# A change to a kernel

A Trainium2 kernel in Tile for eight cores. Each change is traced through the code before it is run; then its result is given, and at the end why.

## The inputs

From the reference program:

~~~python
D_MODEL = 2048
BATCH = 1
SEQ = 256
DEPTH = 2
HEAD_DIM = 128
ATTN_HEADS = 12
ATTN_WIDTH = ATTN_HEADS * HEAD_DIM
DILATION_PATTERNS = ((128, 1), (512, 4), (2048, 16))
ATTN_BLOCK = 128
CONV_WIDTH = 1536
CONV_KERNEL = 3
RET_HEADS = 12
RET_HEAD_DIM = 128
RET_WIDTH = RET_HEADS * RET_HEAD_DIM
RET_CHUNK = 128
ROPE_BASE = 10000.0
NORM_EPS = 1e-6
IN_WIDTHS = (ATTN_WIDTH, ATTN_WIDTH, ATTN_WIDTH, ATTN_WIDTH,
             CONV_WIDTH, CONV_WIDTH, CONV_WIDTH, CONV_WIDTH,
             RET_WIDTH, RET_WIDTH, RET_WIDTH, RET_WIDTH,
             D_MODEL, D_MODEL, D_MODEL)
N_IN = sum(IN_WIDTHS)
kernel_name = "hybrid_dilated_conv_retention_gated_merge"
_drawn_inputs = setup_float32
def setup_float32(seed: int = 0) -> dict:
    key = jax.random.key(0)
    ks = jax.random.split(key, 11)
    f32 = jnp.float32
    x = jax.random.normal(ks[0], (BATCH, SEQ, D_MODEL), f32)
    pre_norm_g = 1.0 + 0.1 * jax.random.normal(ks[1], (DEPTH, D_MODEL), f32)
    post_norm_g = 1.0 + 0.1 * jax.random.normal(ks[2], (DEPTH, D_MODEL), f32)
    w_in = jax.random.normal(ks[3], (DEPTH, D_MODEL, N_IN), f32) * (D_MODEL ** -0.5)
    conv_w = jax.random.normal(ks[4], (DEPTH, CONV_KERNEL, CONV_WIDTH), f32) * (CONV_KERNEL ** -0.5)
    conv_b = 0.02 * jax.random.normal(ks[5], (DEPTH, CONV_WIDTH), f32)
    w_branch_a = jax.random.normal(ks[6], (DEPTH, ATTN_WIDTH, D_MODEL), f32) * (ATTN_WIDTH ** -0.5)
    w_branch_c = jax.random.normal(ks[7], (DEPTH, CONV_WIDTH, D_MODEL), f32) * (CONV_WIDTH ** -0.5)
    w_branch_r = jax.random.normal(ks[8], (DEPTH, RET_WIDTH, D_MODEL), f32) * (RET_WIDTH ** -0.5)
    w_out = jax.random.normal(ks[9], (DEPTH, D_MODEL, D_MODEL), f32) * (D_MODEL ** -0.5)
    return {"x": x, "pre_norm_g": pre_norm_g, "post_norm_g": post_norm_g, "w_in": w_in,
            "conv_w": conv_w, "conv_b": conv_b, "w_branch_a": w_branch_a,
            "w_branch_c": w_branch_c, "w_branch_r": w_branch_r, "w_out": w_out}
def setup_float32(seed=0):
    import zlib
    import numpy as np
    out = dict(_drawn_inputs(seed))
    spreads = {}
    factors = {'conv_b': 3.398}
    for name, (base, spread) in spreads.items():
        noise = np.random.default_rng([zlib.crc32(name.encode()), seed]).standard_normal(out[name].shape)
        drawn = base * np.exp(spread * noise) if base else spread * noise
        out[name] = __import__('jax').numpy.asarray(drawn.astype(out[name].dtype))
    for name, factor in factors.items():
        out[name] = (out[name] * factor).astype(out[name].dtype)
    return out
def setup_inputs():
    return {k: jnp.asarray(v).astype(jnp.bfloat16) for k, v in setup_float32(0).items()}
~~~

## The kernel

This version passes the check below. Parts that the changes do not touch are left out, as marked.

~~~python
import math
import numpy as np
import ml_dtypes
import concourse.bass as bass
from concourse import mybir
BF = mybir.dt.bfloat16
F32 = mybir.dt.float32
ACT = mybir.ActivationFunctionType
ALU = mybir.AluOpType
AX = mybir.AxisListType
D = 2048
S = 256
KT = 16
EPS = 1e-6
AHEAD = 4608
NBUF = 13
SCALE = 128 ** -0.5
def input_shard_spec():
    ax = ("core_a", "core_b", "hbm")
    return {
        "post_norm_g": (None, ax),
        "conv_w": (None, None, ("core_a", "core_b")),
        "conv_b": (None, ("core_a", "core_b")),
        "w_branch_a": (None, None, ax),
        "w_branch_c": (None, None, ax),
        "w_branch_r": (None, None, ax),
        "w_out": (None, None, ax),
    }
# ... lines 29 to 36 left out
    def blk(m):
        return np.concatenate([m[0:128, 0:128], m[128:256, 0:128]], axis=1)
# ... lines 39 to 64 left out
def kernel(tc, ins, outs):
    nc = tc.nc
    v, sc, te, gp, sy = nc.vector, nc.scalar, nc.tensor, nc.gpsimd, nc.sync
    GROUPS = [list(range(8))]
# ... lines 69 to 81 left out
    with contextlib.ExitStack() as es:
        cst = es.enter_context(tc.sbuf_pool(name="cst", bufs=1))
        wp = es.enter_context(tc.sbuf_pool(name="wp", bufs=1))
        wk = es.enter_context(tc.sbuf_pool(name="wk", bufs=2))
# ... lines 86 to 88 left out
        xtm = cst.tile([128, 2, D], BF, name="xtm", tag="ryo", bufs=1)
        ident = cst.tile([128, 128], BF, name="ident")
        prow = cst.tile([64, 128], BF, name="prow")
        wz_ = cst.tile([128, 512], BF, name="wz0", tag="sc0", bufs=1)
        v.memset(ident[:], 0.0)
        v.memset(wz_[:], 0.0)
        gp.affine_select(out=ident[:], in_=ident[:], compare_op=ALU.not_equal, fill=1.0, base=0, pattern=[[-1, 128]], channel_multiplier=1)
        sc.dma_start(out=prow[0:32, :], in_=ins["pre_norm_g"].rearrange("l (k p) -> (l k) p", p=128))
        v.memset(prow[32:64, :], 0.0)
        wps = st.tile([128, 512], F32, name="st")
        for _ in range(5):
            te.matmul(wps[:], lhsT=wz_[:, 0:128], rhs=wz_[:], start=True, stop=True)
        def load_x(q):
            for h in range(2):
                (sc if q == 0 and h == 1 else sy).dma_start(out=xtm[:, h, q * 1024:(q + 1) * 1024],
                             in_=x[0, h * 128:(h + 1) * 128, q * 1024:(q + 1) * 1024])
# ... lines 105 to 107 left out
        SYNC = mybir.DependencyInfo(mybir.DependencyClass.Sync, mybir.DependencyReason.DATA)
        def wdma(dst, src):
# ... lines 110 to 112 left out
            for prev, n in reversed(big):
                total += n
                if total >= AHEAD:
                    tc.add_manual_dep(d.ins, prev.ins.name, SYNC, reason="depth")
                    break
            if big:
                tc.add_manual_dep(d.ins, big[-1][0].ins.name,
# ... lines 120 to 125 left out
        def hold(d, after):
            tc.add_manual_dep(d.ins, after.ins.name, SYNC, reason="hold")
        gates_ = []
        def wtile(shape):
            return wp.tile(shape, BF, name="w", tag="w", bufs=NBUF)
        class Sec:
            def __init__(self, tiles, per):
                self.tiles, self.per = tiles, per
            def k(self, k, sl):
                return self.tiles[k // self.per][:, k % self.per, sl]
        def load_sec(l, off, mid=None):
            ts = []
            for q in range(2):
                t = wtile([128, 8, 384])
                for j in range(2):
                    k0 = q * 8 + j * 4
                    wdma(t[:, j * 4:j * 4 + 4, :], wv_in[l][:, k0:k0 + 4, bass.ds(off, 384)])
                ts.append(t)
                if q == 0 and mid is not None:
                    mid()
            return Sec(ts, 8)
        def load_heads(l, i, mid=None):
            return load_sec(l, hb + 1536 * i, mid)
        def load_gates(l):
            ex = wtile([128, 3, 4, 256])
            ts = []
            for i in range(3):
                src = wv_in[l][:, :, bass.ds(pid * 256 + (18432 + 2048 * i), 256)]
                t = wtile([128, 12, 256])
                for j in range(2):
                    wdma(t[:, j * 6:j * 6 + 6, :], src[:, j * 6:j * 6 + 6, :])
                wdma(ex[:, i], src[:, 12:16, :])
                ts.append(t)
            return lambda i, k, sl: ts[i][:, k, sl] if k < 12 else ex[:, i, k - 12, sl]
        def load_branch(name, l):
            src = ins[name][l].rearrange("(t p) n -> p t n", p=128)
            t = wtile([128, 12, 256])
            for j in range(2):
                wdma(t[:, j * 6:j * 6 + 6, :], src[:, j * 6:j * 6 + 6, :])
            return t
        def load_out(l):
            src = ins["w_out"][l].rearrange("(k p) n -> p k n", p=128)
            t0, t1 = wtile([128, 12, 256]), wtile([128, 4, 256])
            for j in range(2):
                wdma(t0[:, j * 6:j * 6 + 6, :], src[:, j * 6:j * 6 + 6, :])
            wdma(t1[:], src[:, 12:16, :])
            return Sec([t0, t1], 12)
        def half_sec(off, q, l=0, after=None):
            t = wtile([128, 8, 384])
            for j in range(2):
                k0 = q * 8 + j * 4
                if j == 0 and after is not None:
                    hold_on.append(after)
                wdma(t[:, j * 4:j * 4 + 4, :], wv_in[l][:, k0:k0 + 4, bass.ds(off, 384)])
            return t
# ... lines 181 to 184 left out
        cs = cst.tile([128, 2, 256], F32, name="cs")
        sy.dma_start(out=cs[0:64, 0, :], in_=cs_t[bass.ds(typ, 1), 0:64].rearrange("o p t -> p (o t)"))
        sy.dma_start(out=cs[64:128, 1, :], in_=cs_t[bass.ds(typ, 1), 64:128].rearrange("o p t -> p (o t)"))
        fl = cst.tile([128, 8], F32, name="fl")
        gp.dma_start(out=fl[:], in_=fl_t[bass.ds(pid_g, 1)].rearrange("o p t -> p (o t)"))
        gp.dma_start(out=prow[32:36, :], in_=ins["post_norm_g"].rearrange("l (k p) -> (l k) p", p=128))
        gp.dma_start(out=prow[36:54, :], in_=ins["conv_w"].rearrange("l k (b c) -> (l k b) c", c=128))
        gp.dma_start(out=prow[54:60, :], in_=ins["conv_b"].rearrange("l (b c) -> (l b) c", c=128))
        gp.dma_start(out=prow[60:62, :], in_=ins["pre_norm_g"][1, bass.ds(pid_g * 256, 256)].rearrange("(u c) -> u c", c=128))
        grow = cst.tile([1, 256], BF, name="grow")
        gp.dma_start(out=grow[:], in_=ins["post_norm_g"][1:2, :])
        ones = cst.tile([128, 128], BF, name="ones")
        v.memset(ones[:], 1.0)
        nhalf = cst.tile([128, 8], F32, name="nhalf")
        v.memset(nhalf[:], -0.5)
        wrm = cst.tile([128, 1], F32, name="wrm")
        sc.activation(wrm[:], nhalf[:, 0:1], ACT.Tanh, scale=0.5)
        def rpow(dst, src, n):
            gp.tensor_tensor(out=dst, in0=src, in1=nhalf[:, 0:n], op=ALU.pow)
        xT = cst.tile([128, KT, S], BF, name="xT", tag="xT", bufs=1)
        hT = cst.tile([128, KT, S], BF, name="hT")
        ssx = cst.tile([128, 2], F32, name="ssx")
        def rb_diag(r):
            dg = wk.tile([128, 128], BF, name="dg")
            v.tensor_scalar_mul(dg[:], ident[:], r)
            return dg
        def rb_mm(dg):
            rp = st.tile([128, 128], F32, name="st")
            te.matmul(rp[:], lhsT=ones[:], rhs=dg[:], start=True, stop=True)
            return rp
        def row_bcast(r):
            rp = rb_mm(rb_diag(r))
            rb = wk.tile([128, 1, 128], BF, name="rb")
            sc.copy(rb[:, 0, :], rp[:])
            return rb
        xg = cst.tile([128, KT, S], BF, name="xg", tag="rc", bufs=1)
        ssq4 = cst.tile([128, 4], F32, name="ssq4")
        def bk(ap, n, w):
            return ap.rearrange("p (k o) -> p k o", o=1).to_broadcast([128, n, w])
        qb = [acc.tile([128, 1, S], F32, name="acc") for s in range(3)]
        kb = []
        def qk0(c, parts):
            if c == 0 and not kb:
                kb.extend(sm.tile([128, 1, S], F32, name="sm") for s in range(3))
            for qi, s_ in parts:
                banks, wt = ((qb, wq), (kb, wkk))[qi]
                for s in s_:
                    for k in range(c * 8, c * 8 + 8):
                        te.matmul(banks[s][:, 0, :], lhsT=wt.k(k, slice(s * 128, (s + 1) * 128)),
                                  rhs=xg[:, k, :], start=(k == 0), stop=(k == KT - 1))
        def square(h, q):
            junk = cst.tile([128, 1024], BF, name="junk", tag="rh", bufs=1)
            return sc.activation(junk[:], xtm[:, h, q * 1024:(q + 1) * 1024], ACT.Square, accum_out=ssq4[:, 2 * h + q:2 * h + q + 1])
        tps, second = {}, {}
        def xpose(g, h):
            if g == 3:
                tp = tps[3, h] = second[h][:, 4:8, :]
            elif g == 2:
                second[h] = st.tile([128, 8, 128], BF, name="st") if h else acc.tile([128, 8, 128], BF, name="acc")
                tp = tps[2, h] = second[h][:, 0:4, :]
            else:
                tp = tps[g, h] = (acc.tile([128, 4, 128], BF, name="acc") if g and h else sm.tile([128, 4, 128], BF, name="sm"))[:]
            for k in range(4):
                kk = g * 4 + k
                te.transpose(tp[:, k, :], xtm[:, h, kk * 128:(kk + 1) * 128], ident[:])
        def xsl(t, g, h):
            return t[:, g * 4:g * 4 + 4, h * 128:(h + 1) * 128]
        def to_xT(g, h):
            sc.copy(xsl(xT, g, h), tps[g, h])
        def to_xg(g, h, src):
            v.tensor_tensor(xsl(xg, g, h), src, bk(pg[:, g * 4:g * 4 + 4], 4, 128), ALU.mult)
        csR = cst.tile([128, 2, S], F32, name="csR")
        def norm0(h):
            v.tensor_add(ssx[:, h:h + 1], ssq4[:, 2 * h:2 * h + 1], ssq4[:, 2 * h + 1:2 * h + 2])
            rv = wk.tile([128, 2], F32, name="rv")
            v.tensor_scalar(rv[:, 0:1], ssx[:, h:h + 1], 1.0 / D, EPS, ALU.mult, ALU.add)
            rpow(rv[:, 1:2], rv[:, 0:1], 1)
            return rb_diag(rv[:, 1:2])
        def norm0_apply(h, rp):
            hs = slice(h * 128, (h + 1) * 128)
            rb = wk.tile([128, 1, 128], BF, name="rb")
            sc.copy(rb[:, 0, :], rp[:])
            for c in range(2):
                v.tensor_tensor(csR[:, c, hs], cs[:, c, hs], rb[:, 0, :], ALU.mult)
            for g in range(4):
                v.tensor_tensor(xsl(hT, g, h), xsl(xg, g, h), rb[:, 0:1, :].to_broadcast([128, 4, 128]), ALU.mult)
        ET = mybir.EngineType
        with tc.manual_schedule(engines={ET.PE, ET.DVE, ET.Activation, ET.Pool}):
            xpose(0, 0)
            pps = st.tile([128, 32], BF, name="st")
            te.transpose(pps[:], prow[0:32, :], ident[0:32, 0:32])
            pg = cst.tile([128, 32], F32, name="pg")
# ... lines 277 to 281 left out
            for k in range(4, 8):
                sc.activation(xg[:, k, 0:128], tps[1, 0][:, k - 4, :], ACT.Copy, scale=pg[:, k:k + 1])
            to_xg(0, 1, tps[0, 1])
            to_xg(1, 1, tps[1, 1])
            for g in range(2):
                for h in range(2):
                    to_xT(g, h)
            square(0, 0)
            square(1, 0)
            qk0(0, ((0, (0, 1, 2)), (1, (0,))))
            xpose(2, 0)
# ... lines 293 to 298 left out
            xpose(3, 1)
            square(0, 1)
            square(1, 1)
            for g in (2, 3):
                to_xg(g, 1, tps[g, 1])
# ... lines 304 to 306 left out
            dg1 = norm0(1)
            gp.tensor_copy(cs[64:128, 0, :], cs[0:64, 0, :])
            gp.tensor_scalar(cs[0:64, 1, :], cs[64:128, 1, :], -1.0, None, ALU.mult)
            qk0(0, ((1, (2,)),))
            qk0(1, ((0, (0, 1)),))
# ... lines 312 to 315 left out
        r2t = cst.tile([128, 2], F32, name="r2t")
        og2 = cst.tile([128, 2, 2], BF, name="og2")
        R2b = cst.tile([128, S], BF, name="R2b")
        par = cst.tile([128, 64], F32, name="par")
        cpar = cst.tile([128, 24], F32, name="cpar")
        gbc = cst.tile([128, 256], F32, name="gbc")
        xTo = cst.tile([128, 2, S], BF, name="xTo")
        x2o = cst.tile([128, 2, 256], BF, name="x2o")
        xow = cst.tile([128, 2, 256], BF, name="xow")
        cb = cst.tile([128, 384], F32, name="cb")
        dm = cst.tile([128, 3, 384], BF, name="dm")
        epc = cst.tile([128, 3], F32, name="epc")
        pgg = cst.tile([128, 4], F32, name="pgg")
        def load_tables():
            sy.dma_start(out=cb[:, 0:256], in_=cb_t[bass.ds(typ, 1)].rearrange("o p t -> p (o t)"))
            sy.dma_start(out=dm[:, :, 0:256], in_=dm_t[bass.ds(pid, 1)].rearrange("o p s t -> p (o s) t"))
            gp.tensor_copy(cb[:, 256:384], cb[:, 0:128])
            gp.tensor_copy(dm[:, :, 256:384], dm[:, :, 0:128])
            gp.tensor_copy(xow[:], xtm[:, :, bass.ds(pid_g * 256, 256)])
        def setup_params():
            pps2 = st.tile([128, 64], BF, name="st")
# ... lines 337 to 339 left out
            for l in range(2):
                v.tensor_scalar(cpar[:, l * 9 + 6:l * 9 + 9], cpar[:, l * 9 + 6:l * 9 + 9], fl[:, 5:6], None, ALU.add)
            for u in range(2):
                v.tensor_scalar(pgg[:, 2 * u:2 * u + 1], par[:, 32 + u:33 + u], D ** 0.5, None, ALU.mult)
# ... lines 344 to 349 left out
        def scale_residual():
            for g in range(4):
                ks = slice(g * 4, (g + 1) * 4)
                gp.tensor_tensor(xT[:, ks, :], xT[:, ks, :], bk(par[:, 16 + g * 4:20 + g * 4], 4, S), ALU.mult)
        def setup_residual():
            gps = st.tile([128, 256], F32, name="st")
            te.matmul(gps[:], lhsT=ones[0:1, :], rhs=grow[:], start=True, stop=True)
            v.tensor_scalar(gbc[:], gps[:], D ** 0.5, None, ALU.mult)
            tpo = sm.tile([128, 2, S], BF, name="sm")
            for h in range(2):
                for u in range(2):
                    te.transpose(tpo[:, u, h * 128:(h + 1) * 128], xow[:, h, u * 128:(u + 1) * 128], ident[:])
            v.tensor_copy(xTo[:], tpo[:])
        def rotary(bank, cos, sin, dst, n, w):
            t1 = wk.tile([128, 384], BF, name="rt1")
            t2 = wk.tile([128, 384], BF, name="rt2")
            a = t1[:, 0:n * w].rearrange("p (n w) -> p n w", n=n)
            b = t2[:, 0:n * w].rearrange("p (n w) -> p n w", n=n)
            v.tensor_tensor(a, bank, cos.to_broadcast([128, n, w]), ALU.mult)
            v.tensor_tensor(b[0:64], bank[64:128], sin[64:128].to_broadcast([64, n, w]), ALU.mult)
            v.tensor_tensor(b[64:128], bank[0:64], sin[0:64].to_broadcast([64, n, w]), ALU.mult)
            v.tensor_add(dst, a, b)
        def silu2(dst, src, n):
            th = wk.tile([128, 512], BF, name="th")
            t_ = th[:, 0:n]
            sc.activation(t_, src, ACT.Tanh, scale=0.5)
            v.scalar_tensor_tensor(dst, t_, 1.0, src, ALU.add, ALU.mult)
        HS = [slice(0, 128), slice(128, 256)]
        class L:
            pass
        def alloc_heads(l):
            o = L()
            o.qk = wk.tile([128, 2, 3, S], BF, name="qkt", bufs=1)
            o.vt = wk.tile([128, 2, 384], BF, name="vt", bufs=1)
            o.sz = wk.tile([128, 3, S], BF, name="sz", bufs=1)
            return o
        def v_mm(wvv, h, ks, vp=None):
            vp = vp or acc.tile([128, 384], F32, name="acc")
            for k in ks:
                te.matmul(vp[:], lhsT=hT[:, k, HS[h]], rhs=wvv.k(k, slice(0, 384)), start=(k == 0), stop=(k == KT - 1))
            return vp
        def v_post(o, vp, h, rs=None):
            if rs is None:
                sc.copy(o.vt[:, h, :], vp[:])
            else:
                sc.activation(o.vt[:, h, :], vp[:], ACT.Copy, scale=rs)
        def v_half(o, wvv, h, rs=None):
            v_post(o, v_mm(wvv, h, range(KT)), h, rs)
        last_mm = [None]
        def qk_mm(wts, h, ss=(0, 1, 2), banks=None):
            banks = banks or [acc.tile([128, 3, 128], F32, name="acc") for _ in wts]
            def mm(i, s, ks):
                for k in ks:
                    last_mm[0] = te.matmul(banks[i][:, s, :], lhsT=wts[i].k(k, slice(s * 128, (s + 1) * 128)), rhs=hT[:, k, HS[h]],
                                           start=(k == 0), stop=(k == KT - 1))
            if 0 in ss:
# ... lines 406 to 413 left out
        def qk_post(o, banks, h, i0=0):
            for i, bank in enumerate(banks):
                rotary(bank[:], csR[:, 0:1, HS[h]], csR[:, 1:2, HS[h]], o.qk[:, i0 + i, :, HS[h]], 3, 128)
        def z_mm(wz, h, bank=None, ss=range(3)):
            bank = bank or acc.tile([128, 3, 128], F32, name="acc")
            for s in ss:
                for k in range(KT):
                    te.matmul(bank[:, s, :], lhsT=wz.k(k, slice(s * 128, (s + 1) * 128)), rhs=hT[:, k, HS[h]],
                              start=(k == 0), stop=(k == KT - 1))
            return bank
        def z_post(o, bank, h):
            zs = wk.tile([128, 3, 128], BF, name="zs")
            v.tensor_tensor(zs[:], bank[:], R2b[:, HS[h]].rearrange("p (o t) -> p o t", o=1).to_broadcast([128, 3, 128]), ALU.mult)
            z_act(o, zs, h)
        def z_mm3(wz, zb, ks, ss=(0, 1, 2)):
            for s in ss:
                for k in ks:
                    te.matmul(zb[s][:, 0, :], lhsT=wz.k(k, slice(s * 128, (s + 1) * 128)), rhs=hT[:, k, HS[0]],
                              start=(k == 0), stop=(k == KT - 1))
        def z_act(o, zs, h):
            th = wk.tile([128, 512], BF, name="th")
            t3 = th[:, 0:384].rearrange("p (s t) -> p s t", s=3)
            sc.activation(t3, zs[:], ACT.Tanh, scale=0.5)
            v.scalar_tensor_tensor(o.sz[:, :, HS[h]], t3, 1.0, zs[:], ALU.add, ALU.mult)
        def heads(o):
            oh = wk.tile([128, 3, S], BF, name="oh", bufs=1)
            R3 = range(3)
            n3 = lambda nm, shp, dt: [wk.tile(shp, dt, name=nm, tag=nm, bufs=3) for _ in R3]
            sps = []
            for s in R3:
                q_, k_ = o.qk[:, 0, s, :], o.qk[:, 1, s, :]
                sp = sm.tile([128, 384], F32, name="sm")
                te.matmul(sp[:, 0:128], lhsT=q_[:, 0:128], rhs=k_[:, 0:128], start=True, stop=True)
                te.matmul(sp[:, 128:384], lhsT=q_[:, 128:256], rhs=k_[:, 0:256], start=True, stop=True)
                sps.append(sp)
            tt, sd, mx, nm = n3("tt", [128, 384], F32), n3("sd", [128, 384], BF), n3("mx", [128, 2], F32), n3("nm", [128, 2], F32)
            ex, ls, pT = n3("ex", [128, 384], BF), n3("ls", [128, 2], F32), n3("pT", [128, 384], BF)
            pm = sd
            for s in R3:
# ... lines 453 to 456 left out
                v.tensor_tensor(sd[s][:], sps[s][:], dm[:, s, :], ALU.mult)
                sc.activation(ex[s][:, 0:128], tt[s][:, 0:128], ACT.Exp, bias=nm[s][:, 0:1], scale=SCALE, accum_out=ls[s][:, 0:1])
                sc.activation(ex[s][:, 128:384], tt[s][:, 128:384], ACT.Exp, bias=nm[s][:, 1:2], scale=SCALE, accum_out=ls[s][:, 1:2])
            for s in R3:
                v.scalar_tensor_tensor(pm[s][:], ex[s][:], fl[:, 0:1], sd[s][:], ALU.mult, ALU.add)
                tp = sm.tile([128, 384], BF, name="sm")
                for b in range(3):
# ... lines 464 to 466 left out
            for s in R3:
                op = sm.tile([128, 2, 128], F32, name="sm")
                vs = slice(s * 128, (s + 1) * 128)
                te.matmul(op[:, 0, :], lhsT=pT[s][:, 0:128], rhs=o.vt[:, 0, vs], start=True, stop=True)
                te.matmul(op[:, 1, :], lhsT=pT[s][:, 128:256], rhs=o.vt[:, 0, vs], start=True, stop=False)
                te.matmul(op[:, 1, :], lhsT=pT[s][:, 256:384], rhs=o.vt[:, 1, vs], start=False, stop=True)
                ops.append(op)
                ssq = wk.tile([128, 2], F32, name="ssq", bufs=3)
                jk = wk.tile([128, 2, 128], BF, name="jk")
                for h in range(2):
                    sc.activation(jk[:, h, :], op[:, h, :], ACT.Square, accum_out=ssq[:, h:h + 1])
                v1 = wk.tile([128, 2], F32, name="v1", bufs=3)
                v2 = wk.tile([128, 2], F32, name="v2", bufs=3)
                v3 = wk.tile([128, 2], F32, name="v3", bufs=3)
                rr = wk.tile([128, 2], F32, name="rr", bufs=3)
                v.scalar_tensor_tensor(v1[:], ls[s][:], fl[:, 0:1], ls[s][:], ALU.mult, ALU.mult)
                v.tensor_scalar(v2[:], ssq[:], fl[:, 1:2], fl[:, 2:3], ALU.mult, ALU.add)
                v.tensor_add(v3[:], v1[:], v2[:])
                rpow(rr[:], v3[:], 2)
                rrs.append(rr)
            otps = []
            for s in R3:
                on = wk.tile([128, 2, 128], BF, name="on", bufs=3)
                for h in range(2):
                    sc.activation(on[:, h, :], ops[s][:, h, :], ACT.Copy, scale=rrs[s][:, h:h + 1])
                otp = sm.tile([128, 2, 128], BF, name="sm")
                for h in range(2):
                    te.transpose(otp[:, h, :], on[:, h, :], ident[:])
                ot = wk.tile([128, 256], BF, name="ot", bufs=3)
                sc.activation(ot[:], otp[:].rearrange("p h t -> p (h t)"), ACT.Copy, scale=0.5)
                otps.append(ot)
            def finish():
                for s in R3:
                    v.tensor_tensor(oh[:, s, :], otps[s][:], o.sz[:, s, :], ALU.mult)
                return oh
            return finish
        last_oc = [None]
        def conv(l, ws1, ws2, rs=None):
            oc = wk.tile([128, 8, 3, 32], BF, name="oc", bufs=1)
            for b in range(3):
                bank = acc.tile([128, 2, S], F32, name="acc")
                for i, wt in enumerate((ws1, ws2)):
                    for k in range(KT):
                        te.matmul(bank[:, i, :], lhsT=wt.k(k, slice(b * 128, (b + 1) * 128)), rhs=hT[:, k, :],
                                  start=(k == 0), stop=(k == KT - 1))
                if rs is not None:
                    src = wk.tile([128, 2, S], BF, name="csc", bufs=2)
                    v.tensor_tensor(src[:], bank[:], rs.to_broadcast([128, 2, S]), ALU.mult)
                else:
                    src = bank
                th = wk.tile([128, S], BF, name="cth", tag="cth", bufs=2)
                sc.activation(th[:], src[:, 1, :], ACT.Tanh, scale=0.5)
                gt = wk.tile([128, S], BF, name="cgt", tag="cgt", bufs=2)
                sc.activation(gt[:], th[:], ACT.Identity, scale=fl[:, 6:7], bias=fl[:, 7:8])
                m_ = wk.tile([128, S], BF, name="cm", tag="cm", bufs=2)
                v.tensor_tensor(m_[:], src[:, 1, :], gt[:], ALU.mult)
                cu = wk.tile([128, S + 2], F32, name="cu", bufs=2)
                v.memset(cu[:, 0:2], 0.0)
                v.tensor_tensor(cu[:, 2:S + 2], src[:, 0, :], m_[:], ALU.mult)
                def tap(k):
                    return cpar[:, l * 9 + k * 3 + b:l * 9 + k * 3 + b + 1]
                y1 = wk.tile([128, S], F32, name="y1", tag="cy", bufs=2)
                sc.activation(y1[:], cu[:, 2:S + 2], ACT.Identity, scale=tap(2), bias=cpar[:, 18 + l * 3 + b:19 + l * 3 + b])
                y2 = wk.tile([128, S], F32, name="y2", tag="cy", bufs=2)
                v.scalar_tensor_tensor(y2[:], cu[:, 1:S + 1], tap(1), y1[:], ALU.mult, ALU.add)
                last_oc[0] = v.scalar_tensor_tensor(oc[:, :, b, :], cu[:, 0:S].rearrange("p (h t) -> p h t", h=8), tap(0),
                                                       y2[:].rearrange("p (h t) -> p h t", h=8), ALU.mult, ALU.add)
            return oc
        def bcast(cc, i, dst, src):
            inc = cc.remote_dma_broadcast_einops(dst, src, remote_sem=cc.sems[i], repeat="R p f -> S p R f")
            cc.wait_inc(cc.sems[i], inc if isinstance(inc, int) else 16, acquire=[dst])
            return cc.last_trigger
        def conv_send(cc, i, j, oc, xc, rc):
            inc = cc.remote_dma_broadcast_einops(xc[:].rearrange("p r o -> p (r o)"), oc[:].rearrange("p t s o -> p (t s o)"),
                                                 remote_sem=cc.sems[i], rearrange="R p (S c) -> S p (R c)")
            cc.wait_inc(cc.sems[i], inc, acquire=[xc[:]])
            pd = wk.tile([128, 4, 96], BF, name="pd", bufs=1)
            xv = xc[:].rearrange("p (j o) f -> p j o f", o=2)
            last_pd[0] = gp.tensor_tensor(pd[:], xv[:, :, 0, :], xv[:, :, 1, :], ALU.mult)
            bcast(cc, j, rc[:].rearrange("p r j s t -> p r (j s t)"), pd[:].rearrange("p j f -> p (j f)"))
        def gate_mm(wg, i, h, bank=None, us=(0, 1)):
            bank = bank or acc.tile([128, 2, 128], F32, name="acc")
            for u in us:
                for k in range(KT):
                    te.matmul(bank[:, u, :], lhsT=wg(i, k, slice(u * 128, (u + 1) * 128)), rhs=hT[:, k, HS[h]],
                              start=(k == 0), stop=(k == KT - 1))
            return bank
        def gate_post(sg, bank, i, h, rs=None):
            src = bank[:].rearrange("p u t -> p (u t)")
            if rs is not None:
                gsc = wk.tile([128, 2, 128], BF, name="gsc")
                v.tensor_tensor(gsc[:], bank[:], rs[:, HS[h]].rearrange("p (o t) -> p o t", o=1).to_broadcast([128, 2, 128]), ALU.mult)
                src = gsc[:].rearrange("p u t -> p (u t)")
            tg = wk.tile([128, 512], BF, name="th")
            sc.activation(tg[:, 0:256], src, ACT.Tanh, scale=0.5)
            v.tensor_scalar(sg[:, h, i, :], tg[:, 0:256], 0.5, 0.5, ALU.mult, ALU.add)
        def branch_mm(h, bi, rc, rh, wb, us=(0, 1), bank=None):
            gi = (0, 2, 1)[bi]
            bank = bank or acc.tile([128, 2, 128], F32, name="acc")
            for u in us:
                for t in range(12):
                    rhs = rc[:, 4 * h:4 * h + 4, t // 3, t % 3, :] if gi == 1 else rh[:, 2 * gi + t // 3, t % 3, HS[h]]
                    te.matmul(bank[:, u, :], lhsT=wb[gi][:, t, u * 128:(u + 1) * 128], rhs=rhs, start=(t == 0), stop=(t == 11))
            return bank
        last_mg = [None]
        last_pd = [None]
        def branch_post(h, bi, bank, sg, ms):
            gi = (0, 2, 1)[bi]
            m = wk.tile([128, 256], F32, name="mm", bufs=3)
            v.tensor_tensor(m[:], bank[:].rearrange("p u t -> p (u t)"), sg[:, h, gi, :], ALU.mult)
            ms.append(m)
            if bi == 1:
                v.tensor_add(ms[0][:], ms[0][:], ms[1][:])
            if bi == 2:
                mg = wk.tile([128, 256], BF, name="mg", bufs=2)
                last_mg[0] = v.tensor_add(mg[:], ms[0][:], ms[2][:])
                return mg
        def branches_u(h, u, sg, rc, rh, wb):
            us = slice(u * 128, (u + 1) * 128)
            banks = []
            for bi in range(3):
                gi = (0, 2, 1)[bi]
                bank = acc.tile([128, 2, 128], F32, name="acc")
                branch_mm(h, bi, rc, rh, wb, us=(u,), bank=bank)
                m = wk.tile([128, 256], F32, name="mm", bufs=3)
                v.tensor_tensor(m[:, us], bank[:, u, :], sg[:, h, gi, us], ALU.mult)
                banks.append(m)
                if bi == 1:
                    v.tensor_add(banks[0][:, us], banks[0][:, us], m[:, us])
            mg = wk.tile([128, 256], BF, name="mg", bufs=2)
            v.tensor_add(mg[:, us], banks[0][:, us], m[:, us])
            return mg[:, us]
        def branches(h, sg, rc, rh, wb):
            ms = []
            for bi in range(3):
                mg = branch_post(h, bi, branch_mm(h, bi, rc, rh, wb), sg, ms)
            return mg
        def layer_bufs():
            rc = cst.tile([128, 8, 4, 3, 32], BF, name="rc", tag="rc", bufs=1)
            xc = cst.tile([128, 8, 96], BF, name="xc", tag="xc", bufs=1)
            rh = cst.tile([128, 8, 3, 256], BF, name="rh", tag="rh", bufs=1)
            rm = [cst.tile([128, 8, 256], BF, name=f"rm{h}") for h in range(2)]
            return rc, rh, rm, xc
        def flat(ap):
            return ap.rearrange("p r s f -> p r (s f)")
# ... lines 612 to 624 left out
        for g in range(2):
            n = 2 if g == 0 else 1
            zp = acc.tile([128, 512], F32, name="acc")
            for s in range(n):
                for k in range(KT):
                    te.matmul(zp[:, s * 256:(s + 1) * 256], lhsT=wz.k(k, slice((g * 2 + s) * 128, (g * 2 + s + 1) * 128)),
                              rhs=hT[:, k, :], start=(k == 0), stop=(k == KT - 1))
            silu2(o0.sz[:, g * 2:g * 2 + n, :].rearrange("p s t -> p (s t)"), zp[:, 0:n * 256], n * 256)
        rc, rh, rm, xc = layer_bufs()
        ryo = cst.tile([128, 2, 8, 256], BF, name="ryt", tag="ryo", bufs=1)
        rst = cst.tile([128, 2, 8, 3], F32, name="rst")
        with tc.collective(replica_groups=GROUPS, shared_outs=[rc[:], xc[:], rh[:], rm[0][:], rm[1][:], ryo[:], rst[:]], sems=9) as cc:
            oh = finish()
            bcast(cc, 0, flat(rh[:]), oh[:].rearrange("p s f -> p (s f)"))
            oc = conv(0, ws1, ws2)
            setup_residual()
            conv_send(cc, 6, 1, oc, xc, rc)
            wg = load_gates(0)
            wa_, wr_ = [load_branch(n, 0) for n in ("w_branch_a", "w_branch_r")]
# ... lines 644 to 647 left out
            sg = wk.tile([128, 2, 3, 256], BF, name="sg", bufs=1)
            ysend = [wk.tile([128, 256], BF, name=f"ys{h}", bufs=1) for h in range(2)]
            ystat = [wk.tile([128, 3], F32, name=f"yt{h}", bufs=1) for h in range(2)]
            ygs = [wk.tile([128, 2, 128], BF, name=f"yg{h}", bufs=1) for h in range(2)]
            def out_mm(h):
                yp = acc.tile([128, 2, 128], F32, name="acc")
                for u in range(2):
                    for k in range(KT):
                        te.matmul(yp[:, u, :], lhsT=wo.k(k, slice(u * 128, (u + 1) * 128)),
                                  rhs=rm[h][:, k // 2, (k % 2) * 128:(k % 2 + 1) * 128],
                                  start=(k == 0), stop=(k == KT - 1))
                return yp
            def out_post(h, yp):
                ygg = ysend[h][:].rearrange("p (u t) -> p u t", u=2)
                sq = wk.tile([128, 2, 2, 128], BF, name="sq", bufs=2)
                sc.activation(sq[:, 0], yp[:], ACT.Square)
                for u in range(2):
                    v.scalar_tensor_tensor(sq[:, 1, u, :], yp[:, u, :], pgg[:, 2 * u:2 * u + 1], xTo[:, u, HS[h]], ALU.mult, ALU.mult)
                for u in range(2):
                    sc.activation(ygg[:, u, :], yp[:, u, :], ACT.Copy, scale=pgg[:, 2 * u + 1:2 * u + 2])
                return sq
            def out_send(h, sq, yp):
                sp = st.tile([128, 4], F32, name="st")
                for u in range(2):
                    te.matmul(sp[:, 0:2], lhsT=sq[:, 0, u, :], rhs=og2[:, u, :], start=(u == 0), stop=(u == 1))
                for u in range(2):
                    te.matmul(sp[:, 2:3], lhsT=sq[:, 1, u, :], rhs=ones[:, 0:1], start=(u == 0), stop=(u == 1))
                trig = v.tensor_add(ystat[h][:], sp[:, 0:3], epc[:])
                bcast(cc, 7 + h, rst[:, h], ystat[h][:])
                bcast(cc, 4 + h, ryo[:, h], ysend[h][:])
                for u in range(2):
                    v.tensor_scalar_mul(ygs[h][:, u, :], yp[:, u, :], pgg[:, 2 * u:2 * u + 1])
                return trig
            def bd_r1(h):
                stt_ = wk.tile([128, 3], F32, name="stt")
                v.reduce_sum(stt_[:], rst[:, h].rearrange("p r s -> p s r"), axis=AX.X)
                rv = wk.tile([128, 6], F32, name="rv2")
                rpow(rv[:, 1:2], stt_[:, 0:1], 1)
                return stt_, rv
            def bd_rb(rp):
                rb1 = wk.tile([128, 1, 1, 128], BF, name="rb2", bufs=1)
                sc.copy(rb1[:, 0, 0, :], rp[:])
                return rb1
            def bd_u(h, rb1):
                def part(g, eng):
                    t1 = wk.tile([128, 4, 128], BF, name="bt1", bufs=4)
                    ryv = ryo[:, h, g * 2:g * 2 + 2, :]
                    eng.tensor_tensor(t1[:].rearrange("p (r u) t -> p r u t", r=2), ryv.rearrange("p r (u t) -> p r u t", u=2),
                                      rb1[:].to_broadcast([128, 2, 2, 128]), ALU.mult)
                    return t1
                def add(g, t1, eng):
                    ks = slice(g * 4, (g + 1) * 4)
                    eng.tensor_tensor(hT[:, ks, HS[h]], t1[:], xT[:, ks, HS[h]], ALU.add)
                t3 = part(3, gp)
                add(3, t3, gp)
                for g in range(3):
                    add(g, part(g, v), v)
            def bd_r2(h, stt_, rv):
                v.tensor_scalar(rv[:, 2:3], stt_[:, 1:2], rv[:, 1:2], None, ALU.mult)
                v.scalar_tensor_tensor(rv[:, 3:4], stt_[:, 2:3], 2.0, rv[:, 2:3], ALU.mult, ALU.add)
                v.scalar_tensor_tensor(rv[:, 4:5], rv[:, 3:4], rv[:, 1:2], ssx[:, h:h + 1], ALU.mult, ALU.add)
                v.tensor_scalar(rv[:, 5:6], rv[:, 4:5], 1.0 / D, EPS, ALU.mult, ALU.add)
                rpow(r2t[:, h:h + 1], rv[:, 5:6], 1)
                return rb_diag(r2t[:, h:h + 1])
            def bd_r2b(h, rp):
                sc.copy(R2b[:, HS[h]], rp[:])
            def bd_csr(h):
                for c in range(2):
                    v.tensor_tensor(csR[:, c, HS[h]], cs[:, c, HS[h]], R2b[:, HS[h]], ALU.mult)
            def own_residual(h, rv):
                xtp = sm.tile([128, 2, 128], BF, name="sm")
                for u in range(2):
                    te.transpose(xtp[:, u, :], ygs[h][:, u, :], ident[:])
                v.scalar_tensor_tensor(x2o[:, h, :], xtp[:].rearrange("p u d -> p (u d)"), rv[:, 1:2], xow[:, h, :], ALU.mult, ALU.add)
            def q_mm3(h):
                bq = [(acc if h else sm).tile([128, 1, 128], F32, name="acc" if h else "sm") for _ in range(3)]
                for g in range(4):
                    for s_ in range(3):
                        for k in range(g * 4, g * 4 + 4):
                            te.matmul(bq[s_][:, 0, :], lhsT=wq.k(k, slice(s_ * 128, (s_ + 1) * 128)), rhs=hT[:, k, HS[h]],
                                      start=(k == 0), stop=(k == KT - 1))
                return bq
            def q_evac(bq):
                q32 = wk.tile([128, 3, 128], F32, name="q32", tag="tt", bufs=3)
                for s_ in range(3):
                    sc.copy(q32[:, s_, :], bq[s_][:, 0, :])
                return q32
            with tc.manual_schedule(engines={ET.PE, ET.DVE, ET.Activation, ET.Pool}):
# ... lines 736 to 741 left out
                gate_post(sg, gb, 0, 1)
                mg = branch_post(0, 2, branch_mm(0, 2, rc, rh, wb), sg, ms)
                bcast(cc, 2, rm[0][:], mg[:])
                hold_on.append(last_mg[0])
                wq = load_heads(1, 0)
                gate_post(sg, gate_mm(wg, 1, 1), 1, 1)
                gb = gate_mm(wg, 2, 1, us=(0,))
                yp = out_mm(0)
                gate_mm(wg, 2, 1, gb, us=(1,))
                sq = out_post(0, yp)
                hold_on.append(out_send(0, sq, yp))
                gate_post(sg, gb, 2, 1)
                wkk, wvv = load_heads(1, 1), load_heads(1, 2)
# ... lines 755 to 762 left out
                m1 = wk.tile([128, 256], F32, name="mm", bufs=3)
# ... lines 764 to 766 left out
                v.tensor_add(ms[0][:], ms[0][:], m1[:])
                ms.append(m1)
                mg = branch_post(1, 2, bk2, sg, ms)
                bcast(cc, 3, rm[1][:], mg[:])
                wz0 = half_sec(hb + 1536 * 3, 0, 1)
                dg2 = bd_r2(0, st0, rv0)
# ... lines 773 to 779 left out
                qk_post(o1, bk_, 0, 1)
                yp = out_mm(1)
                vp = v_mm(wvv, 0, range(0, 6))
                sq = out_post(1, yp)
                trig1 = out_send(1, sq, yp)
                wz = Sec([wz0, half_sec(hb + 1536 * 3, 1, 1, trig1)], 8)
                v_mm(wvv, 0, range(6, 16), vp)
                v_post(o1, vp, 0, r2t[:, 0:1])
                zb = [sm.tile([128, 1, 128], F32, name="sm") for _ in range(3)]
# ... lines 789 to 796 left out
                bd_r2b(1, rb_mm(dg2))
                bd_csr(1)
                zs = wk.tile([128, 3, 128], BF, name="zs")
                for s_ in range(3):
                    v.tensor_tensor(zs[:, s_, :], zb[s_][:, 0, :], R2b[:, HS[0]], ALU.mult)
                z_act(o1, zs, 0)
                bk_ = qk_mm((wkk,), 1)
                qk_post(o1, [q32], 1)
                qk_post(o1, bk_, 1, 1)
        with tc.issue_after(last_mm[0].ins):
            own_residual(0, rv0)
            own_residual(1, rv1)
            v_half(o1, wvv, 1, r2t[:, 1:2])
            finish = heads(o1)
            ws1, ws2 = load_sec(1, cvb), load_sec(1, cvb + 3072)
            z_post(o1, z_mm(wz, 1), 1)
        rc, rh, rm, xc = layer_bufs()
        x2f = cst.tile([128, 8, 2, 256], BF, name="x2f", tag="xT", bufs=1)
        fin = cst.tile([128, 2, 8, 256], BF, name="fin", tag="ryo", bufs=1)
        fst = cst.tile([128, 2, 8, 3], F32, name="fst")
        with tc.collective(replica_groups=GROUPS, shared_outs=[rc[:], xc[:], rh[:], rm[0][:], rm[1][:], x2f[:], fin[:], fst[:]], sems=11) as cc:
            oh = finish()
            bcast(cc, 0, flat(rh[:]), oh[:].rearrange("p s f -> p (s f)"))
            oc = conv(1, ws1, ws2, R2b[:].rearrange("p (o t) -> p o t", o=1))
            conv_send(cc, 7, 1, oc, xc, rc)
            wg = load_gates(1)
            wa_, wr_, wc_ = [load_branch(n, 1) for n in ("w_branch_a", "w_branch_r", "w_branch_c")]
            wb = [wa_, wc_, wr_]
            wo = load_out(1)
            sg = wk.tile([128, 2, 3, 256], BF, name="sg", bufs=1)
            bcast(cc, 4, flat(x2f[:]), x2o[:].rearrange("p h f -> p (h f)"))
            fss = [wk.tile([128, 3], F32, name=f"fs{h}", bufs=1) for h in range(2)]
            for fs in fss:
                gp.memset(fs[:, 2:3], D * EPS / 8)
            def fin_mm(h):
                yp = [acc.tile([128, 128], F32, name="acc") for _ in range(2)]
                for v_ in range(2):
                    for c in range(2):
                        for r in range(8):
                            te.matmul(yp[c][:], lhsT=rm[h][:, r, v_ * 128:(v_ + 1) * 128], rhs=wo.k(2 * r + v_, slice(c * 128, (c + 1) * 128)),
                                      start=(v_ == 0 and r == 0), stop=(v_ == 1 and r == 7))
                return yp
            def fin_send(h, yp):
                fs = fss[h]
                jk2 = wk.tile([128, 256], BF, name="jk2", tag="mg", bufs=2)
                yg = wk.tile([128, 256], BF, name="yg", tag="mg", bufs=2)
                for c in range(2):
                    cs_ = slice(c * 128, (c + 1) * 128)
                    sc.activation(jk2[:, cs_], yp[c][:], ACT.Square, accum_out=fs[:, c:1 + c])
                    v.tensor_tensor(yg[:, cs_], yp[c][:], gbc[:, cs_], ALU.mult)
                bcast(cc, 9 + h, fst[:, h], fs[:])
                bcast(cc, 5 + h, fin[:, h], yg[:])
            def fin_r(h):
                s1 = wk.tile([128, 2], F32, name="s1")
                v.reduce_sum(s1[:, 0:1], fst[:, h], axis=AX.XY)
                rpow(s1[:, 1:2], s1[:, 0:1], 1)
                return s1[:, 1:2]
            def fo_tile():
                return wtile([128, 12, 256])[:, 0:4, :]
            def fin_scale(h, r0, r1, fo, r, eng):
                yv = fin[:, h, r0:r1, :]
                if eng == "a":
                    sc.activation(fo, yv, ACT.Copy, scale=r)
                else:
                    v.tensor_scalar(fo, yv, r, None, ALU.mult)
            def fin_add(h, r0, r1, fo):
                v.tensor_add(fo, fo, x2f[:, r0:r1, h, :])
            def fin_store(h, r0, r1, fo, eng=sy):
                eng.dma_start(out=out[0, h * 128:(h + 1) * 128, r0 * 256:r1 * 256], in_=fo.rearrange("p r f -> p (r f)"))
            with tc.manual_schedule(engines={ET.PE, ET.DVE, ET.Activation, ET.Pool}):
                for h in range(2):
                    for i in range(3):
                        gate_post(sg, gate_mm(wg, i, h), i, h, R2b)
                bcast(cc, 2, rm[0][:], branches(0, sg, rc, rh, wb)[:])
                for u in range(2):
                    bcast(cc, (3, 8)[u], rm[1][:, :, u * 128:(u + 1) * 128], branches_u(1, u, sg, rc, rh, wb))
                fin_send(0, fin_mm(0))
                yp1 = fin_mm(1)
                rs_ = [fin_r(0)]
                fin_send(1, yp1)
                rs_.append(fin_r(1))
                for h in range(2):
                    f0 = wtile([128, 12, 256])[:, 0:4, :]
                    f1 = wtile([128, 12, 256])[:, 0:3, :]
                    f2 = wtile([128, 12, 256])[:, 0:1, :]
                    fin_scale(h, 7, 8, f2, rs_[h], "a")
                    fin_scale(h, 4, 7, f1, rs_[h], "a")
                    gp.tensor_tensor(f2, f2, x2f[:, 7:8, h, :], ALU.add)
                    fin_scale(h, 0, 4, f0, rs_[h], "v")
                    fin_add(h, 0, 4, f0)
                    fin_store(h, 0, 4, f0)
                    fin_add(h, 4, 7, f1)
                    fin_store(h, 7, 8, f2, sc if h else sy)
                    fin_store(h, 4, 7, f1)
~~~

## The check

Each version is built for the chip and then run in the instruction-level simulator with its race detector on. The run must end, and the outputs must be finite and agree with the reference within bounds. A version can fail by a data race, a semaphore race, a deadlock, NaN or inf, wrong values, a read of memory that it has not written, or a refusal by the build. The simulator fills memory that was never written with NaN and refuses most reads of bytes that still belong to an earlier tile. Tile gives a tile its slot at its first write; tiles of one tag take their slots in the order in which the code first writes them, while other ready work may be reordered; a deadlock over slots is found when the kernel is built.

## Change 1, to the kernel above

~~~diff
--- before.py
+++ after.py
@@ -839,30 +839,45 @@
             def fin_send(h, yp):
                 fs = fss[h]
                 jk2 = wk.tile([128, 256], BF, name="jk2", tag="mg", bufs=2)
-                yg = wk.tile([128, 256], BF, name="yg", tag="mg", bufs=2)
-                for c in range(2):
-                    cs_ = slice(c * 128, (c + 1) * 128)
-                    sc.activation(jk2[:, cs_], yp[c][:], ACT.Square, accum_out=fs[:, c:1 + c])
-                    v.tensor_tensor(yg[:, cs_], yp[c][:], gbc[:, cs_], ALU.mult)
+                yg = [wk.tile([128, 128], BF, name="yg", bufs=4) for _ in range(2)]
+                def mult(c):
+                    v.tensor_tensor(yg[c][:], yp[c][:], gbc[:, c * 128:(c + 1) * 128], ALU.mult)
+                def square(c):
+                    sc.activation(jk2[:, c * 128:(c + 1) * 128], yp[c][:], ACT.Square, accum_out=fs[:, c:1 + c])
+                def send(c):
+                    return cc.remote_dma_broadcast_einops(fin[:, h, :, c * 128:(c + 1) * 128], yg[c][:], remote_sem=cc.sems[5 + h],
+                                                          repeat="R p f -> S p R f")
+                mult(0)
+                square(0)
+                n = send(0)
+                square(1)
+                mult(1)
                 bcast(cc, 9 + h, fst[:, h], fs[:])
-                bcast(cc, 5 + h, fin[:, h], yg[:])
+                n += send(1)
+                cc.wait_inc(cc.sems[5 + h], n, acquire=[fin[:, h]])
             def fin_r(h):
                 s1 = wk.tile([128, 2], F32, name="s1")
                 v.reduce_sum(s1[:, 0:1], fst[:, h], axis=AX.XY)
                 rpow(s1[:, 1:2], s1[:, 0:1], 1)
                 return s1[:, 1:2]
-            def fo_tile():
-                return wtile([128, 12, 256])[:, 0:4, :]
-            def fin_scale(h, r0, r1, fo, r, eng):
-                yv = fin[:, h, r0:r1, :]
-                if eng == "a":
-                    sc.activation(fo, yv, ACT.Copy, scale=r)
-                else:
-                    v.tensor_scalar(fo, yv, r, None, ALU.mult)
             def fin_add(h, r0, r1, fo):
                 v.tensor_add(fo, fo, x2f[:, r0:r1, h, :])
             def fin_store(h, r0, r1, fo, eng=sy):
                 eng.dma_start(out=out[0, h * 128:(h + 1) * 128, r0 * 256:r1 * 256], in_=fo.rearrange("p r f -> p (r f)"))
+            def fin_scale(h, r):
+                f0, f1, f2 = fo = [wtile([128, 12, 256])[:, 0:n, :] for n in (4, 3, 1)]
+                sc.activation(f2, fin[:, h, 7:8, :], ACT.Copy, scale=r)
+                sc.activation(f1, fin[:, h, 4:7, :], ACT.Copy, scale=r)
+                v.tensor_scalar(f0, fin[:, h, 0:4, :], r, None, ALU.mult)
+                fin_add(h, 0, 4, f0)
+                fin_store(h, 0, 4, f0)
+                return fo
+            def fin_rest(h, fo):
+                f0, f1, f2 = fo
+                gp.tensor_tensor(f2, f2, x2f[:, 7:8, h, :], ALU.add)
+                fin_add(h, 4, 7, f1)
+                fin_store(h, 7, 8, f2, sc if h else sy)
+                fin_store(h, 4, 7, f1)
             with tc.manual_schedule(engines={ET.PE, ET.DVE, ET.Activation, ET.Pool}):
                 for h in range(2):
                     for i in range(3):
@@ -870,21 +885,11 @@
                 bcast(cc, 2, rm[0][:], branches(0, sg, rc, rh, wb)[:])
                 for u in range(2):
                     bcast(cc, (3, 8)[u], rm[1][:, :, u * 128:(u + 1) * 128], branches_u(1, u, sg, rc, rh, wb))
-                fin_send(0, fin_mm(0))
+                    fin_send(0, fin_mm(0))
                 yp1 = fin_mm(1)
-                rs_ = [fin_r(0)]
+                r0 = fin_r(0)
                 fin_send(1, yp1)
-                rs_.append(fin_r(1))
-                for h in range(2):
-                    f0 = wtile([128, 12, 256])[:, 0:4, :]
-                    f1 = wtile([128, 12, 256])[:, 0:3, :]
-                    f2 = wtile([128, 12, 256])[:, 0:1, :]
-                    fin_scale(h, 7, 8, f2, rs_[h], "a")
-                    fin_scale(h, 4, 7, f1, rs_[h], "a")
-                    gp.tensor_tensor(f2, f2, x2f[:, 7:8, h, :], ALU.add)
-                    fin_scale(h, 0, 4, f0, rs_[h], "v")
-                    fin_add(h, 0, 4, f0)
-                    fin_store(h, 0, 4, f0)
-                    fin_add(h, 4, 7, f1)
-                    fin_store(h, 7, 8, f2, sc if h else sy)
-                    fin_store(h, 4, 7, f1)
+                fo = fin_scale(0, r0)
+                r1 = fin_r(1)
+                fin_rest(0, fo)
+                fin_rest(1, fin_scale(1, r1))
~~~

### Trace

1. The diff, hunk by hunk.
 - `fin_send`: `yg` becomes two [128, 128] BF tiles (tag `yg`, bufs=4). `jk2` stays on tag `mg`. The single `bcast(cc, 5 + h, ...)` becomes two sends on `cc.sems[5 + h]` into column halves of `fin[:, h]`, followed by one `wait_inc` of the sum. `sems[9 + h]` still carries `fst[:, h]`.
 - `fo_tile` and the old `fin_scale` are removed. A new `fin_scale(h, r)` and `fin_rest(h, fo)` hold the output stage, on tag `w`.
 - Main block: `fin_send(0, fin_mm(0))` moves right by one level, into `for u in range(2)`. The tail becomes `fin_scale(0, r0)`, `fin_r(1)`, `fin_rest(0, fo)`, `fin_rest(1, ...)`.

2. Operands of the new `fin_send`. `v.tensor_tensor(yg[c][:], yp[c][:], gbc[...], ALU.mult)` has shapes [128,128] throughout, one PSUM input and one SBUF input. That is legal, since the Trainium skill's PSUM page allows VectorE one PSUM tensor input. `sc.activation(jk2[...], yp[c][:], ACT.Square, accum_out=fs[:, c:1 + c])` is unchanged: c=0 gives column 0, c=1 gives column 1, and column 2 comes from `gp.memset(fs[:, 2:3], ...)`. All three columns are written before the `fst` send.

3. Do ScalarE and VectorE collide on the bank of `yp[c]`? For c=0 the order is mult then square, for c=1 square then mult. Both engines read the same `acc` tile, and Tile serializes a same-bank pair of two engines within one tensor. Nothing overlaps, so this closes.

4. Do the two half sends cover `fin[:, h]`? c=0 writes columns 0:128 of all 8 rank slots, c=1 writes 128:256. Together that is 256 columns by 8 ranks. A column-sliced destination already appears in `rm[1][:, :, u * 128:(u + 1) * 128]`. The wait takes `n = send(0)` plus `send(1)`, so within one call it needs the whole of both sends from all ranks. `n +=` needs numbers. `bcast` guards with `isinstance(inc, int)`, while `conv_send` passes `inc` straight to `wait_inc`; the printed lines do not show a non-integer here. One call taken alone is closed.

5. Slots. Tag `yg` has 4 slots of 256 bytes, 1 KiB in all, a small growth; the total cannot be formed from the printed lines. Tag `mg` (bufs=2) now gets only `jk2` from each call. Tag `w`: the tiles are created f0, f1, f2 and first written f2, f1, f0. All have the shape [128, 12, 256], and h=0 uses three of 13 slots, then h=1 three more. No slot has to wait on a later instruction.

6. The output stage. `fin_rest(0, fo)` reads f2 and f1, written by `fin_scale(0, r0)`. f0 is added and stored inside `fin_scale`. For h=0 the store engine of f2 is `sy`, for h=1 `sc`, as before. `r0` comes from `fin_r(0)` and `r1` from `fin_r(1)`, each a fresh `s1` slot (wk bufs=2). Every read has a writer, and the block is consistent.

7. Now the loop, by hand.
~~~
for u in range(2):
    bcast(cc, (3, 8)[u], rm[1][...], branches_u(1, u, ...))
    fin_send(0, fin_mm(0))
~~~
 - u=0: `branches_u(1, 0)`, send on sem 3. Then `fin_mm(0)` reads `rm[0]`, `fst[:, 0]` is sent on sem 9, and `fin[:, 0]` is sent on sem 5 in two halves, with waits on 9 and 5.
 - u=1: `branches_u(1, 1)`, send on sem 8. Then `fin_mm(0)` again, with a second `fst[:, 0]` on sem 9 and a second pair on sem 5, and second waits on both.
 - Afterwards `fin_mm(1)` and `fin_send(1, yp1)` use sems 10 and 6 once.
 So `fin_send(0, ...)` runs twice per core, and semaphores 5 and 9 each carry two rounds from all eight cores.

8. Are the values damaged? Both rounds compute from the same `rm[0]` and `wo`, so the second payload should equal the first: `yg` from the same PSUM sums, and `fs` rewritten to the same numbers. Wrong values do not follow directly, since a late or repeated write carries the same bytes.

9. Does anything keep a core from starting round 2 before another core has finished round 1? Round 2 on core A needs `branches_u(1, 1, ...)`, which reads `rc`, `rh`, `sg` and `wb`, and `fin_mm(0)`, which reads `rm[0]`, acquired through sem 2. It needs a free `yg` slot (four exist, so round 2 reuses none of round 1's), an `mg` slot, and `fs` free of A's own earlier send. None of these depends on `fst[:, 0]` or `fin[:, 0]` having arrived from core B. The waits carry `acquire=[fst[:, h]]` and `acquire=[fin[:, h]]`, whose compute readers (`fin_r(0)`, `fin_scale(0, r0)`) come after the loop. Whether the wait also stalls the sending queue is not printed. Even if it did, it would be a wait on a count that several senders feed.

10. The count. Let one full round on sem 9 be worth W from eight ranks. The first wait asks for W, the second for a further W. If core A is ahead and core B behind, a receiver can hold A's rounds 1 and 2 plus round 1 of six others: eight shares, equal to W, with B's missing. The first wait is then met by an increment of round 2 in place of B's round 1. Sem 5 has the same shape with two halves per rank. The Trainium skill's DMA page warns of exactly this: two transfers in flight sharing one semaphore let the earlier wait pass on the later one's increments. If the queue does stall at the first wait, A cannot reach round 2 until it has received everything, yet another receiver may still lack B's increment, since arrivals at different cores are not ordered.

11. A second effect: round 2 rewrites `fst[:, 0]` and `fin[:, 0]` on remote cores, with nothing by which the receiver says that round 1 has been consumed or has landed. The same skill page states that two DMAs are not ordered, even on one engine. That is a write-after-write on the same remote bytes, a data race in form. It stems from the same repeated call.

12. Would the code before the change have met this? There each index among 0, 7, 1, 4, 2, 3, 8, 9, 10, 5, 6 was used by one logical transfer: eleven names for `sems=11`. That one-use property is lost for 5 and 9 only. `wdma`, `heads`, `qk_mm`, `setup_params` and the tables are partly left out, and none touches these two semaphores in printed lines.

13. Weighing. The operands, shapes, slots and the reordered output stage close. The re-indented `fin_send(0, fin_mm(0))` stays open: it repeats a whole exchange on sems 5 and 9, whose waits increments from different rounds can meet. A data race on `fst`/`fin` is the nearest alternative, and a builder refusal of a reused semaphore is possible but not shown. The forecast is a failure by a semaphore race.

Verdict before the run: it fails with a semaphore race (chance of passing: 7 in 100).

### Result

The version failed with a data race.

~~~text
concourse.bass_interp.WorkerRaceCondition: Worker process crashed during simulation: 1 (exit code 1), 4 (exit code 1), 5 (exit code 1), 7 (exit code 1), 8 (exit code 1)
Worker 1 raised bass_rust.RaceCondition: Multi-core race on fin_2055: prior op issued by core 1, current op issued by core 1 (detected on core 0)
WRITE(fin_2055) without proper synchronization with prior op WRITE(fin_2055) that updates collective_5_88 to 28, but this WRITE only waited on collective_5_88 >= 16.
Prior Instruction I-2657 :  PL RemoteDMABroadcastHostgenTriggerAnt wait:S[DVE_88]>=267 out=[dt.bfloat16@fin_2055_set:[[4096, 128], [256, 8], [1, 128]]] in=[dt.bfloat16@yg_2653_set:[[128, 128], [1, 128]]] contiguous_bytes=256 remote_sem=106 remote_sem_name=collective_5_88 local_sem_update=SyncUpdate(sync_type='semaphore', id=133, ant_name='DMAHOSTGEN1_88', update_mode='sem-add-imm', update_value=16, update_reg=None) src_stride_d=0 src_stride_i=262144 src_stride_j=0 dst_stride_s=512 dst_stride_i=262144 dst_stride_j=0 dim_i=128 dim_j=1 dst_shared=False cce=0 cce_dtype=0 replica_group_size=8 port_ [cut]
Current Instruction I-2753 :  PL RemoteDMABroadcastHostgenTriggerAnt wait:S[DVE_88]>=274 out=[dt.bfloat16@fin_2055_set:[[4096, 128], [256, 8], [1, 128]]] in=[dt.bfloat16@yg_2749_set:[[128, 128], [1, 128]]] contiguous_bytes=256 remote_sem=106 remote_sem_name=collective_5_88 local_sem_update=SyncUpdate(sync_type='semaphore', id=133, ant_name='DMAHOSTGEN1_88', update_mode='sem-add-imm', update_value=16, update_reg=None) src_stride_d=0 src_stride_i=262144 src_stride_j=0 dst_stride_s=512 dst_stride_i=262144 dst_stride_j=0 dim_i=128 dim_j=1 dst_shared=False cce=0 cce_dtype=0 replica_group_size=8 por [cut]
Prior Instruction Traceback:
File "kernel.py", line 888, in kernel
fin_send(0, fin_mm(0))
File "kernel.py", line 852, in fin_send
n = send(0)
File "kernel.py", line 848, in send
return cc.remote_dma_broadcast_einops(fin[:, h, :, c * 128:(c + 1
~~~

## Trying a fix

Step 11 found it: `fin_send(0, fin_mm(0))` inside the `u` loop. Core 1's prior WRITE of fin_2055 (I-2657) takes collective_5_88 to 28 on core 0; core 1's repeated WRITE (I-2753) waited only for 16. The exchange must run once, after the loop.

~~~diff
--- before.py
+++ after.py
@@ -886,5 +886,5 @@
                 for u in range(2):
                     bcast(cc, (3, 8)[u], rm[1][:, :, u * 128:(u + 1) * 128], branches_u(1, u, sg, rc, rh, wb))
-                    fin_send(0, fin_mm(0))
+                fin_send(0, fin_mm(0))
                 yp1 = fin_mm(1)
                 r0 = fin_r(0)
~~~

With one call per `h`, each byte of `fin[:, h]` and `fst[:, h]` is pushed once per sender. The two halves touch disjoint columns, add 16 each, and their readers wait for all 32. The remaining risk is a fault in the reordered output stage that the race hid; its tiles, engines and store order were traced and look consistent, and the build already accepted a version with more tiles. A pass is expected. Chance of passing: 91 in 100.

The patched version passed the check.

The run confirms that one exchange for h=0 ends the race and that the output stage passes; the patched version was not run on a chip. The patch cures the fault. It gives up only the early start of `fin_send(0, ...)` before `branches_u(1, 1, ...)`; a guard `if u == 0` in the loop would keep that, untested. "pushed once per sender" is false: each byte lies in one sender's rank slot and is pushed once.

## Why change 1 failed

The deciding rule is that a second instruction's write to the same remote bytes must be ordered behind the first one's landing. The message applies it, and the Trainium skill's DMA page agrees: two DMAs are not ordered, even on one engine, and a wait for the first one's completion count orders them. Before the change the call stood outside the loop, so each byte of `fin[:, 0]` was pushed once.

On a chip only the checker objects, by reasoning not run: both rounds send equal bytes from the same `rm[0]`, `wo` and `gbc`, and reads after the loop wait for both rounds' counts.

The trace in hindsight. Step 7 reached the repeated call, and step 11 named the write-after-write on `fin[:, 0]`, though it called it a data race only "in form", and step 13 ranked it below a semaphore race. Step 10 treats the declared wait itself as an instruction that round 2's increments could meet early. `cc.wait_inc(cc.sems[5 + h], n, acquire=[fin[:, h]])` executes nothing by default, so what matters is which later accesses it orders.

Step 9 left open whether it stalls the queue, and listed only `fin_r(0)` and `fin_scale(0, r0)` as users of the acquired buffers. It missed that round 2's own sends write `fin[:, h]` again. Asking what orders that second write behind the first one's landing on the receiver would have put the data race first. Step 8's equal bytes are right but bear on values, not on the detector.

To carry over. When an indentation change puts a remote push inside a loop, list each destination range it writes on each trip. A second instruction's push to the same remote bytes needs an order behind the first one's landing; test that before the semaphore counts.
